# A change to a kernel

A Trainium2 kernel in raw Bass for eight cores. Each change is traced through the code before it is run; then its result is given, and at the end why.

## The inputs

From the reference program:

~~~python
D_MODEL = 1024
BATCH = 1
SEQ = 1024
DEPTH = 1
N_POOL_GROUPS = 4
POOL_WINDOWS = (2, 4, 8, 16)
D_POOL = D_MODEL // 2
POOL_GROUP_DIM = D_POOL // N_POOL_GROUPS
HEAD_DIM = 64
D_ATTN = D_MODEL - D_POOL
N_HEADS = D_ATTN // HEAD_DIM
D_MIX = D_POOL + D_ATTN
D_IN = D_POOL + 3 * D_ATTN
D_FF = ((8 * D_MODEL // 3 + 255) // 256) * 256
CONV_WIDTH = 3
Q_BLOCK = 128
N_MOD = 6
EPS = 1e-6
kernel_name = "hybrid_pool_stickbreaking_convffn_adaln"
_drawn_inputs = setup_inputs
def setup_inputs(seed: int = 0) -> dict:
    key = jax.random.key(seed)
    ks = jax.random.split(key, 20)
    f32 = jnp.float32
    n = lambda k, shape, s: jax.random.normal(k, shape, f32) * s
    return {
        "x": n(ks[0], (BATCH, SEQ, D_MODEL), 1.0),
        "c": n(ks[1], (BATCH, D_MODEL), 1.0),
        "ada_w": n(ks[2], (DEPTH, D_MODEL, N_MOD * D_MODEL), 0.5 * D_MODEL ** -0.5),
        "ada_b": n(ks[3], (DEPTH, N_MOD * D_MODEL), 0.02),
        "norm1_g": 1.0 + n(ks[4], (DEPTH, D_MODEL), 0.05),
        "w_in": n(ks[5], (DEPTH, D_MODEL, D_IN), D_MODEL ** -0.5),
        "pool_w": n(ks[6], (DEPTH, N_POOL_GROUPS, POOL_GROUP_DIM, POOL_GROUP_DIM), POOL_GROUP_DIM ** -0.5),
        "pool_b": n(ks[7], (DEPTH, N_POOL_GROUPS, POOL_GROUP_DIM), 0.02),
        "pool_scale": 1.0 + n(ks[8], (DEPTH, D_POOL), 0.1),
        "q_norm_g": 1.0 + n(ks[9], (DEPTH, HEAD_DIM), 0.05),
        "k_norm_g": 1.0 + n(ks[10], (DEPTH, HEAD_DIM), 0.05),
        "attn_out_g": 1.0 + n(ks[11], (DEPTH, N_HEADS, HEAD_DIM), 0.05),
        "w_out": n(ks[12], (DEPTH, D_MIX, D_MODEL), D_MIX ** -0.5),
        "norm2_g": 1.0 + n(ks[13], (DEPTH, D_MODEL), 0.05),
        "w_up": n(ks[14], (DEPTH, D_MODEL, 2 * D_FF), D_MODEL ** -0.5),
        "conv_w": n(ks[15], (DEPTH, CONV_WIDTH, 2 * D_FF), CONV_WIDTH ** -0.5),
        "conv_b": n(ks[16], (DEPTH, 2 * D_FF), 0.02),
        "w_down": n(ks[17], (DEPTH, D_FF, D_MODEL), D_FF ** -0.5),
    }
def setup_inputs(seed=0):
    import zlib
    import numpy as np
    out = dict(_drawn_inputs(seed))
    spreads = {}
    factors = {'norm1_g': 3.821,
     'pool_b': 8.0,
     'pool_scale': 3.098,
     'q_norm_g': 8.0,
     'k_norm_g': 8.0,
     'attn_out_g': 5.294,
     'norm2_g': 3.852,
     'conv_b': 8.0}
    for name, (base, spread) in spreads.items():
        noise = np.random.default_rng([zlib.crc32(name.encode()), seed]).standard_normal(out[name].shape)
        drawn = base * np.exp(spread * noise) if base else spread * noise
        out[name] = __import__('jax').numpy.asarray(drawn.astype(out[name].dtype))
    for name, factor in factors.items():
        out[name] = (out[name] * factor).astype(out[name].dtype)
    return out
~~~

## The kernel

This version passes the check below. Parts that the changes do not touch are left out, as marked.

~~~python
from contextlib import ExitStack
import numpy as np
import concourse.bass as bass
from concourse import mybir
F32 = mybir.dt.float32
F32R = mybir.dt.float32r
BF16 = mybir.dt.bfloat16
ALU = mybir.AluOpType
ACT = mybir.ActivationFunctionType
AXIS = mybir.AxisListType
P = 128
CORES = 8
S = 1024
D = 1024
KT = D // P
DP = 512
GROUPS = 4
POOL_WINDOWS = (2, 4, 8, 16)
HEADS, HD = 8, 64
PAIRS = HEADS * HD // P
DFF = 2816
FT = DFF // P
NB = S // P
CONV_HALO = 2
HALO = 18
RUN = P // 2
HQ, SEG = RUN + CONV_HALO, RUN + HALO
Q, OWN = 2 * HQ, 2 * SEG
QOFF = HALO - CONV_HALO
EPS = 1e-6
MASKED = -1e30
CH = 1024
HALF = 512
STEPS = NB + 1
MIXED = (1, 2, 3)
FIRST_IN = 4
MASKED_STEPS = 6
UH = HEADS // 2
UC = UH * HQ
NU = 2
SCALE1, SHIFT1, GATE1, SHIFT2, SCALE2, GATE2 = range(6)
ADA_ORDER = (1, 0, 2, 3, 4, 5)
QUARTERS, GATE2_STEPS = 4, 3
KEYS_FIRST, VALUES_FIRST = (1, 2, 3, 4, 0), 3
EARLY = len(KEYS_FIRST)
X_ORDER = (1, 2, 0, 3, 4, 5, 6, 7)
X_NTH = {b: n + 1 for n, b in enumerate(X_ORDER)}
K_NTH = {b: n + 1 for n, b in enumerate(KEYS_FIRST + (5, 6, 7))}
KBUFS = 5
XBUFS = 5
X_HOME = {**{b: (b, XBUFS + b) for b in range(EARLY)}, 5: (0, 1), 6: (3, 2), 7: (4, XBUFS + 4)}
UNITS = (("k", 5), ("k", 6), ("k", 7), ("v", 5), ("v", 6), ("v", 7))
FILL = [(kind, b, k) for kind, b in UNITS for k in range(KT)]
FILL_TO = {1: (4, 8), 2: (11, 15), 3: (19, 22), 4: (26, 29), 5: (33, 36), 6: (40, 44), 7: (48, 48)}
POOL_IN = 1
DOWN_LAG = 2
SUMS_BEFORE = ((16, 17, 18), (19,))
SUMS_IN = tuple(tuple(range(a, b)) for a, b in ((20, 22), (22, 24), (24, 26), (26, 29), (29, 32), (32, 35), (35, 38), (38, 40), (40, 40)))
OUT_FIRST = 5
GATE2_IN = {6: 0, 9: 1, 12: 2, 15: 3}
FIRST = (("c", KT), ("ident", P))
HEAD = (("scale1_b", KT), ("n1", KT), ("q_g", 1), ("k_g", 1))
PAR = (("of_a", len(MIXED)), ("of_b", len(MIXED)), ("bias_a", len(MIXED)), ("bias_b", len(MIXED)), ("last_a", FIRST_IN),
       ("goes_on", FIRST_IN), ("valid", 1), ("ada_b", 5 * KT), ("n2", KT), ("pool_b", GROUPS), ("pool_s", GROUPS),
       ("out_g", PAIRS), ("conv_w", 3 * 2 * FT), ("conv_b", 2 * FT))
TAB = (("headavg", P), ("tri", P), ("keep", Q), ("invcnt", GROUPS * Q))
TAB2 = (("masks", MASKED_STEPS * HQ),)
def columns_of(fields):
    cols, end = {}, 0
    for name, n in fields:
        cols[name] = slice(end, end + n)
        end += n
    return cols, end
FIRST_COL, FIRST_END = columns_of(FIRST)
PAR_COL, PAR_END = columns_of(PAR)
HEAD_COL, HEAD_END = columns_of(HEAD)
TAB_COL, TAB_END = columns_of(TAB)
TAB2_COL, TAB2_END = columns_of(TAB2)
def weight_stream():
    s = [("ada", 0), ("x", 1), ("wk", 0), ("x", 2), ("ada", 1), ("x", 0), ("ada", 2), ("wk", 1), ("x", 3), ("ada", 3), ("x", 4),
         ("ada", 4), ("wk", 2), ("ada", 5), ("ada", 6), ("wk", 3), ("ada", 7), ("wv", 0), ("ada", 8), ("wv", 1), ("ada", 9),
         ("wv", 2), ("ada", 10), ("wv", 3), ("xr", 0), ("ada", 11), ("xr", 1), ("ada", 12), ("xr", 2), ("xr", 3), ("ada", 13),
         ("xr", 4), ("ada", 14), ("ada", 15)]
    s += [("q", j) for j in range(KT // 2)] + [("u", g) for g in range(GROUPS)]
    s += [("ada", n) for n in range(16, 21)] + [("x", 5), ("x", 6), ("xr", 5), ("xr", 6), ("ada", 21), ("x", 7)]
    s += [("ada", 22), ("ada", 23), ("ada", 24), ("xr", 7)]
    s += [("ada", n) for n in range(25, 5 * KT)] + [("out", m) for m in range(KT)]
    for f in range(FT):
        s += [("gate", f), ("val", f), ("down", f)]
        if f % 2 and f < 2 * QUARTERS:
            s += [("gate2", f - 1), ("gate2", f)]
    return s
STREAM = weight_stream()
ROWS_IN = ("x", "xr")
OWN_SLOT = {("xr", 5): 1, ("xr", 6): 0, ("xr", 7): 1, ("ada", 38): 0, ("ada", 39): 1}
RING0 = 5
RING1 = 16
def hybrid_layer(nc, w, cb, head, xb, xr, xo, first, par, tab, tab2, g2b, pw, out):
    with ExitStack() as ctx:
        base = (nc.sbuf_base + 31) // 32 * 32
        top = [base]
        def at(name, shape, dt, off):
            return nc.alloc_sbuf_tensor_at(name, shape, dt, offset=off)
        def take(nbytes):
            off = top[0]
            top[0] = (off + nbytes + 31) // 32 * 32
            assert top[0] <= 229368, top[0]
            return off
        def new(name, shape, dt=F32):
            n = 4 if dt != BF16 else 2
            for d in shape[1:]:
                n *= d
            return at(name, shape, dt, take(n))
# ... lines 114 to 126 left out
        wk_hi, wk_lo, wv_hi, wv_lo = (at(name, [P, KT, HALF], F32R, kv_at + KT * HALF * 4 * j)
                                      for j, name in enumerate(("wk_hi", "wk_lo", "wv_hi", "wv_lo")))
        ring += [at(f"ring{RING0 + j}", [P, CH], F32, kv_at + 4 * CH * j) for j in range(RING1)]
        x_at = take(2 * XBUFS * KT * P * 4)
# ... lines 131 to 184 left out
        ps = ctx.enter_context(nc.psum_tensor("ps", [P, 8, 512], F32))
        KP, VP, KTB, Z0, O0 = 0, 1, 2, 3, 6
        def c_(name, a=0, b=None):
            t, sl = ((head_sb, HEAD_COL[name]) if name in HEAD_COL else (par_sb, PAR_COL[name]) if name in PAR_COL else
                     (tab_sb, TAB_COL[name]) if name in TAB_COL else (first_sb, FIRST_COL[name]))
            return t[:, sl.start + a:(sl.stop if b is None else sl.start + b)]
        def bc(ap, shape, axis):
            return ap.unsqueeze(axis).broadcast_to(shape)
        ident, headavg, tri = c_("ident"), c_("headavg"), c_("tri")
        def sem(name):
            return ctx.enter_context(nc.semaphore(name))
# ... lines 196 to 237 left out
        s_silu, s_ff, s_ffhi, s_fflo = sem("silu_ready"), sem("ff_ready"), sem("ff_hi_ready"), sem("ff_lo_ready")
        s_wdhi, s_wdlo, s_down = sem("wd_hi_ready"), sem("wd_split"), sem("down_used")
        s_fin, s_rows = sem("ffn_gated"), [sem(f"out_quarter{j}_ready") for j in range(QUARTERS)]
# ... lines 241 to 243 left out
        W_SLOT = RING0 + RING1
# ... lines 245 to 266 left out
        def arrived(chunk):
            return s_ring[slot_of[chunk]], fill_of[chunk]
# ... lines 269 to 276 left out
        def raw(chunk, k=None):
            t = ring[slot_of[chunk]]
            return t[:, :] if k is None else t[:, P * k:P * k + P]
        def half_of(kind, k):
            return raw((kind, k // 2))[:, HALF * (k % 2):HALF * (k % 2) + HALF]
        def flat(ap):
            return ap.rearrange("p a b -> p (a b)")
        def uc(g):
            return slice(UC * g, UC * g + UC)
        def zps(t, g):
            return ps[:, Z0 + (NU * t + g) % 3, 0:UC]
        def runs(ap):
            return ap.rearrange("p (r t) -> p r t", r=2)
        def own_rows(ap):
            return runs(ap)[:, :, CONV_HALO:]
        def taken(ap):
            return runs(ap)[:, :, QOFF:]
        def runs_of(t):
            return (0,) if t < MIXED[0] else (1,) if t > MIXED[-1] else (0, 1)
        def unit_ps(kind, b):
            return ps[:, (KP, VP)[UNITS.index((kind, b)) % 2], :]
        def k_ps(b):
            return ps[:, (Z0 + 2, VP, O0, O0 + 1, KP)[b], :] if b < EARLY else unit_ps("k", b)
        def v_ps(b):
            return ps[:, (VP, O0, O0 + 1, KP, VP)[b], :] if b < 5 else unit_ps("v", b)
        def proj_ps(m):
            return ps[:, KP + m // 3, Q * (m % 3):Q * (m % 3) + Q]
        def y_ps(g):
            return ps[:, VP if g < 3 else KP, Q * (g % 3):Q * (g % 3) + Q]
        def quarter(j):
            return slice(256 * j, 256 * j + 256)
        def residual(engine, j):
            cols = quarter(j)
            return engine.tensor_tensor(out_rows[:, cols], out_rows[:, cols], x2_rows[:, cols], ALU.add)
        def x_cols(b):
            return x_raw[b][:, :], flat(x_hi[b][:, :, :]), flat(x_lo[b][:, :, :])
        def up_ps(f, half):
            return ps[:, Z0 + f % 3 if half == 0 else (KTB, O0, O0 + 1)[f % 3], 0:Q]
        gate2_tile = {j: f for f, j in GATE2_IN.items()}
        def gate2_ps(f):
            return ps[:, (KTB, O0, O0 + 1)[f % 3], 256:512]
        block = ctx.enter_context(nc.Block())
        @block.sync
        def _(sp):
# ... lines 321 to 363 left out
            for j in range(QUARTERS):
                cols = quarter(j)
                sp.wait_ge(s_rows[j], 1)
                sp.dma_start(out[:, cols], out_rows[:, cols]).then_inc(s_out, 16)
            sp.wait_ge(s_out, 16 * QUARTERS)
        @block.gpsimd
# ... lines 370 to 375 left out
            def chained(ins):
                ins.then_inc(s_pool, 1)
                steps[0] += 1
                pool.wait_ge(s_pool, steps[0])
# ... lines 380 to 426 left out
        def _(act):
# ... lines 428 to 433 left out
            def wk_high(k):
                act.wait_ge(*arrived(("wk", k // 2)))
                act.wait_ge(s_gain, k + 1)
                a_.activation(wk_hi[:, k, :], half_of("wk", k), ACT.Identity, scale=gain[:, k:k + 1]).then_inc(s_wkhi, 1)
            def wv_high(k):
                act.wait_ge(*arrived(("wv", k // 2)))
                a_.activation(wv_hi[:, k, :], half_of("wv", k), ACT.Identity, scale=gain[:, k:k + 1]).then_inc(s_wvhi, 1)
            def x_high(b):
                act.wait_ge(s_xin[b], 16)
                if b >= EARLY:
                    act.wait_ge(*{5: (s_used, 1), 6: (s_used, 4), 7: (s_v, 5)}[b])
                src, hi, _ = x_cols(b)
                a_.activation(hi, src, ACT.Identity).then_inc(s_xhi, 1)
            def own_squares():
                act.wait_ge(s_xo, 16)
                a_.activation(sq[:, :, :], x_own[:, :, :], ACT.Square).then_inc(s_sq, 1)
            def own_rstd():
                act.wait_ge(s_ms, 1)
                a_.activation(rstd_own[:, :], ps[:, KTB, 0:OWN], ACT.Ln, bias=EPS, scale=1.0 / D).then_inc(s_msread, 1)
                act.wait_ge(s_msread, 1)
                a_.activation(rstd_own[:, :], rstd_own[:, :], ACT.Exp, scale=-0.5).then_inc(s_rstd, 1)
            def own_tile(k):
                act.wait_ge(s_ownnorm, 1)
                act.wait_ge(s_shift, k + 1)
                n = KT * SHIFT1 + k
                a_.activation(h_own[:, k, :], h_own[:, k, :], ACT.Identity, scale=gain[:, k:k + 1],
                              bias=modc[:, n:n + 1]).then_inc(s_hown, 1)
            def row_rstd(b):
                act.wait_ge(*arrived(("xr", b)))
                a_.activation(raw(("xr", b)), raw(("xr", b)), ACT.Square, accum_out=xss[:, b:b + 1]).then_inc(s_xsq, 1)
                act.wait_ge(s_xsq, b + 1)
                a_.activation(rstd_x[:, b:b + 1], xss[:, b:b + 1], ACT.Ln, bias=EPS, scale=1.0 / D).then_inc(s_rstdln, 1)
                act.wait_ge(s_rstdln, b + 1)
                a_.activation(rstd_x[:, b:b + 1], rstd_x[:, b:b + 1], ACT.Exp, scale=-0.5).then_inc(s_rstdx, 1)
            def shift_row(half):
                act.wait_ge(s_shps, half + 1)
                a_.activation(shift_b[:, HALF * half:HALF * half + HALF], ps[:, KTB, :], ACT.Identity).then_inc(s_shb, 1)
            def query_squares():
                act.wait_ge(s_qk, KT)
                for bank, n, lo in ((Z0, 3 * Q, 0), (Z0 + 1, Q, 3 * Q)):
                    a_.activation(qsq[:, lo:lo + n], ps[:, bank, 0:n], ACT.Square).then_inc(s_qsq, 1)
            def query_rstd():
                for j, (bank, n, lo) in enumerate(((Z0 + 2, 3 * Q, 0), (KTB, Q, 3 * Q))):
                    act.wait_ge(s_qms, j + 1)
                    a_.activation(qsq[:, lo:lo + n], ps[:, bank, 0:n], ACT.Ln, bias=EPS).then_inc(s_qrstd, 1)
                act.wait_ge(s_qrstd, 2)
                a_.activation(qsq[:, :], qsq[:, :], ACT.Exp, scale=-0.5).then_inc(s_qrstd, 1)
            def pooled_input(j, bank, a, b):
                act.wait_ge(s_used, (3, 4)[j])
                a_.activation(u_cols[:, a:b, :], ps[:, bank, 0:(b - a) * OWN].rearrange("p (g t) -> p g t", t=OWN),
                              ACT.Identity).then_inc(s_ucols, 1)
            def key_raw(b):
                act.wait_ge(s_k, K_NTH[b])
                a_.activation(k_rows[b][:, :], k_ps(b), ACT.Identity).then_inc(s_kraw, 1)
            def value_raw(b):
                act.wait_ge(s_v, b + 1)
                a_.activation(v_rows[b][:, :], v_ps(b), ACT.Identity).then_inc(s_vraw, 1)
            def key_squares(b):
                act.wait_ge(s_kev, b + 1)
                if b == 1:
                    act.wait_ge(s_setup, 4)
                if b >= 2:
                    act.wait_ge(s_kturn, b - 1)
                a_.activation(ksq[b % 2][:, :], k_rows[b % KBUFS][:, :], ACT.Square).then_inc(s_ksq, 1)
            def key_rstd(b):
                act.wait_ge(s_ksum, b + 1)
                if b:
                    act.wait_ge(s_kn, b)
                a_.activation(krstd[:, :], ksum[:, :], ACT.Ln, bias=EPS, scale=1.0 / HD).then_inc(s_krstd, 1)
                act.wait_ge(s_krstd, 2 * b + 1)
                a_.activation(krstd[:, :], krstd[:, :], ACT.Exp, scale=-0.5).then_inc(s_krstd, 1)
            def key_cols(b):
                act.wait_ge(s_kturn, b + 1)
                if b >= 2:
                    act.wait_ge(s_z, NU * (b - 1))
                    act.wait_ge(s_kfirst, min(b - 1, FIRST_IN))
                a_.activation(kT[b % 2][:, :], ps[:, KTB, :], ACT.Identity).then_inc(s_kT, 1)
# ... lines 511 to 536 left out
            def later_high(t):
                for g in range(NU):
                    act.wait_ge(s_later, NU * t + g + 1)
                    act.wait_ge(s_e, NU * t + g + 1)
                    scale = c_("goes_on", t, t + 1) if t < FIRST_IN else 1.0
                    a_.activation(later_hi[:, uc(g)], later[:, uc(g)], ACT.Identity, scale=scale).then_inc(s_laterhi, 1)
            x_high(1)
            wk_high(0)
            x_high(2)
            wk_high(1)
            x_high(0)
            wk_high(2)
            x_high(3)
            wk_high(3)
            x_high(4)
            for k in range(4, KT):
                wk_high(k)
            own_squares()
            for k in range(6):
                wv_high(k)
            own_rstd()
            for b in KEYS_FIRST[:4]:
                key_raw(b)
            for k in range(6, KT):
                wv_high(k)
            for k in range(KT):
                if k < EARLY:
                    row_rstd(k)
                own_tile(k)
            for b in range(VALUES_FIRST):
                value_raw(b)
            shift_row(0)
            key_squares(0)
            key_rstd(0)
            value_raw(3)
            shift_row(1)
            key_squares(1)
# ... lines 574 to 630 left out
            def ff_high(f):
                act.wait_ge(s_ff, f + 1)
                if f > DOWN_LAG:
                    act.wait_ge(s_down, f - DOWN_LAG)
                a_.activation(ff_hi[f % (DOWN_LAG + 1)][:, :], ff[f % 2][:, :], ACT.Identity).then_inc(s_ffhi, 1)
            for f in range(FT):
                conv_base(f, 0, up_ps(f, 0), cgate, s_gate)
                if f:
                    ff_high(f - 1)
                act.wait_ge(*arrived(("down", f)))
                if f > DOWN_LAG:
                    act.wait_ge(s_down, f - DOWN_LAG)
                a_.activation(wd_hi[f % (DOWN_LAG + 1)][:, :], raw(("down", f)), ACT.Identity).then_inc(s_wdhi, 1)
                act.wait_ge(s_conv, 2 * f + 1)
                a_.activation(silu[f % 2][:, :], cgate[f % 2][:, :], ACT.Silu).then_inc(s_silu, 1)
# ... lines 646 to 648 left out
        def _(dve):
            v_ = nc.vector
            links = [0]
            def chained(ins):
                ins.then_inc(s_dchain, 1)
                links[0] += 1
                dve.wait_ge(s_dchain, links[0])
            def add_bias(which):
                a = KT * which
                return v_.tensor_tensor(modc[:, a:a + KT], mod_sum[:, a:a + KT], c_("ada_b", a, a + KT), ALU.add)
            def ada_sum(n):
                dve.wait_ge(*arrived(("ada", n)))
                src = raw(("ada", n))
                v_.scalar_tensor_tensor(out=src, in0=src, scalar=1.0, in1=c_row, op0=ALU.mult, op1=ALU.mult,
                                        accum_out=mod_sum[:, n:n + 1]).then_inc(s_adasum, 1)
            def gain_of(k):
                dve.wait_ge(s_adasum, k + 1)
                v_.tensor_scalar(gain[:, k:k + 1], mod_sum[:, k:k + 1], modc[:, k:k + 1], c_("n1", k, k + 1), ALU.add,
                                 ALU.mult).then_inc(s_gain, 1)
            def shift_of(k):
                n = KT * SHIFT1 + k
                dve.wait_ge(s_adasum, n + 1)
                if k == 0:
                    dve.wait_ge(s_par, 16)
                v_.tensor_scalar(modc[:, n:n + 1], mod_sum[:, n:n + 1], c_("ada_b", n, n + 1), None,
                                 ALU.add).then_inc(s_shift, 1)
            def wk_low(k):
                dve.wait_ge(s_wkhi, k + 1)
                v_.scalar_tensor_tensor(out=wk_lo[:, k, :], in0=half_of("wk", k), scalar=gain[:, k:k + 1],
                                        in1=wk_hi[:, k, :].bitcast(F32), op0=ALU.mult,
                                        op1=ALU.subtract).then_inc(s_wklo, 1)
            def wv_low(k):
                dve.wait_ge(s_wvhi, k + 1)
                v_.scalar_tensor_tensor(out=wv_lo[:, k, :], in0=half_of("wv", k), scalar=gain[:, k:k + 1],
                                        in1=wv_hi[:, k, :].bitcast(F32), op0=ALU.mult,
                                        op1=ALU.subtract).then_inc(s_wvlo, 1)
            def x_low(b):
                dve.wait_ge(s_xhi, X_NTH[b])
                src, hi, lo = x_cols(b)
                v_.tensor_tensor(lo, src, hi.bitcast(F32), ALU.subtract).then_inc(s_xlo, 1)
            def shift_product(kind, k):
                n = KT * SHIFT1 + k
                total, done = ((shift_sum[0], s_shk), (shift_sum[1], s_shv))[kind == "wv"]
                dve.wait_ge(s_shift, k + 1)
                if k == 0:
                    ins = v_.tensor_scalar(total[:, :], half_of(kind, k), modc[:, n:n + 1], None, ALU.mult)
                else:
                    dve.wait_ge(done, k)
                    ins = v_.scalar_tensor_tensor(out=total[:, :], in0=half_of(kind, k), scalar=modc[:, n:n + 1],
                                                  in1=total[:, :], op0=ALU.mult, op1=ALU.add)
                ins.then_inc(done, 1)
            def normed_rows(dst, src, b, cols):
                return v_.scalar_tensor_tensor(out=dst, in0=src, scalar=rstd_x[:, b:b + 1], in1=shift_b[:, cols],
                                               op0=ALU.mult, op1=ALU.add)
            def key_rows(b):
                rows = k_rows[b % KBUFS][:, :]
                dve.wait_ge(s_rstdx, b + 1)
                dve.wait_ge(s_shb, 1)
                if 0 < b < EARLY:
                    dve.wait_ge(s_kraw, b)
                    src = rows
                else:
                    dve.wait_ge(s_k, K_NTH[b])
                    if b >= KBUFS:
                        dve.wait_ge(s_kn, b - KBUFS + 1)
                    src = k_ps(b)
                normed_rows(rows, src, b, slice(0, HALF)).then_inc(s_kev, 1)
            def value_rows(b):
                dve.wait_ge(s_rstdx, b + 1)
                dve.wait_ge(s_shb, 2)
                if b < 5:
                    dve.wait_ge(s_vraw, b + 1)
                    src = v_rows[b][:, :]
                else:
                    dve.wait_ge(s_v, b + 1)
                    src = v_ps(b)
                normed_rows(v_rows[b][:, :], src, b, slice(HALF, 2 * HALF)).then_inc(s_vev, 1)
            def key_sums(b):
                dve.wait_ge(s_ksq, b + 1)
                if b:
                    dve.wait_ge(s_krstd, 2 * b)
                v_.tensor_reduce(ksum[:, :], ksq[b % 2][:, :].rearrange("p (h d) -> p h d", d=HD), AXIS.X,
                                 ALU.add).then_inc(s_ksum, 1)
            def key_norm(b):
                dve.wait_ge(s_krstd, 2 * b + 2)
                v_.tensor_tensor(kn[b % 2][:, :].rearrange("p (h d) -> p h d", d=HD),
                                 k_rows[b % KBUFS][:, :].rearrange("p (h d) -> p h d", d=HD),
                                 bc(krstd[:, :], [P, HEADS, HD], 2), ALU.mult).then_inc(s_kn, 1)
# ... lines 737 to 743 left out
            def later_sums(t):
                for g in range(NU):
                    dve.wait_ge(s_loss, NU * t + g + 1)
                    if t == 0:
                        v_.tensor_copy(later[:, uc(g)], loss[:, uc(g)]).then_inc(s_later, 1)
                        continue
                    dve.wait_ge(s_laterlo, NU * (t - 1) + g + 1)
                    scale = c_("goes_on", t - 1, t) if t <= FIRST_IN else 1.0
                    v_.scalar_tensor_tensor(out=later[:, uc(g)], in0=later[:, uc(g)], scalar=scale, in1=loss[:, uc(g)],
                                            op0=ALU.mult, op1=ALU.add).then_inc(s_later, 1)
            def later_low(t):
                for g in range(NU):
                    dve.wait_ge(s_laterhi, NU * t + g + 1)
                    scale = c_("goes_on", t, t + 1) if t < FIRST_IN else 1.0
                    v_.scalar_tensor_tensor(out=later_lo[:, uc(g)], in0=later[:, uc(g)], scalar=scale,
                                            in1=later_hi[:, uc(g)].bitcast(F32), op0=ALU.mult,
                                            op1=ALU.subtract).then_inc(s_laterlo, 1)
# ... lines 761 to 768 left out
            def pick_keys(b):
                dve.wait_ge(s_kT, b + 1)
                pick(kT_first, kT[b % 2], b, s_kfirst)
            def pick_values(b):
                dve.wait_ge(s_vev, b + 1)
                pick(v_first, v_rows[b], b, s_vfirst)
            def mixed_queries(n):
                q = q_mix[n][:, :, :, :].rearrange("p h m t -> p (h m) t")
                a, b = (q_pad[:, :, :, r, :].rearrange("p h m t -> p (h m) t") for r in range(2))
                v_.tensor_scalar(q, a, c_("of_a", n, n + 1), None, ALU.mult).then_inc(s_qmixa, 1)
                dve.wait_ge(s_qmixa, n + 1)
                v_.scalar_tensor_tensor(out=q, in0=b, scalar=c_("of_b", n, n + 1), in1=q, op0=ALU.mult,
                                        op1=ALU.add).then_inc(s_qmix, 1)
            def pool_maps():
                dve.wait_ge(s_y, 1)
                for g in range(GROUPS):
                    v_.tensor_scalar(mix[:, g, :], y_ps(g), c_("pool_b", g, g + 1), c_("pool_s", g, g + 1), ALU.add,
                                     ALU.mult).then_inc(s_mixp, 1)
            def gate2_quarter(j, f):
                cols = quarter(j)
                if j == 0:
                    dve.wait_ge(s_g2b, 16)
                v_.tensor_tensor(gate2_b[:, cols], gate2_ps(f), gate2_b[:, cols], ALU.add).then_inc(s_g2, 1)
            def padded_queries():
                dve.wait_ge(s_qrstd, 3)
                dve.wait_ge(s_setup, 1)
                dve.wait_ge(s_fill, 3)
                for bank, n, m in ((Z0, 3, 0), (Z0 + 1, 1, 3)):
                    for par in range(2):
                        rows = slice(HD * par, HD * par + HD)
                        v_.scalar_tensor_tensor(out=q_pad[rows, par, m:m + n, :, :].rearrange("p m r t -> p (m r t)"),
                                                in0=ps[rows, bank, 0:n * Q], scalar=qk_gain[rows, :],
                                                in1=qsq[rows, Q * m:Q * (m + n)],
                                                op0=ALU.mult, op1=ALU.mult).then_inc(s_qpad, 1)
            def scale_of(k):
                ada_sum(k)
                gain_of(k)
# ... lines 806 to 825 left out
            for k in range(5, KT):
                scale_of(k)
                if k > 5:
                    wk_low(k - 1)
            ada_sum(KT)
            shift_of(0)
            wk_low(KT - 1)
# ... lines 833 to 837 left out
            for k in range(1, KT):
                ada_sum(KT + k)
                shift_of(k)
                if k + 2 < KT:
# ... lines 842 to 851 left out
                    v_.tensor_copy(ident_b[:, :], ident).then_inc(s_setup, 1)
                if k == 5:
                    dve.wait_ge(s_tab2, 16)
                    v_.tensor_copy(flat(mask_b[:, :, :]), tab2_sb[:, TAB2_COL["masks"]]).then_inc(s_setup, 1)
            for k in range(3):
                shift_product("wv", k)
            key_rows(0)
            shift_product("wv", 3)
            key_sums(0)
            shift_product("wv", 4)
            key_norm(0)
            for k in range(5, KT):
                shift_product("wv", k)
            key_rows(1)
            key_rows(2)
            key_sums(1)
            key_rows(3)
            key_norm(1)
            for n in SUMS_BEFORE[0]:
                ada_sum(n)
            for b in range(VALUES_FIRST):
                value_rows(b)
            padded_queries()
            key_rows(4)
            value_rows(3)
            dve.wait_ge(s_qpad, 4)
            for n in range(2):
                mixed_queries(n)
            for n in SUMS_BEFORE[1]:
                ada_sum(n)
            for t in range(STEPS):
                if t:
                    later_low(t - 1)
                losses(t)
                if t == 8:
                    pool_maps()
                if t + 1 < STEPS:
                    later_sums(t)
                if t < 3:
                    x_low(t + 5)
                if t < 6:
                    key_sums(t + 2)
                if t == 0:
                    value_rows(4)
                elif t in (2, 3, 4):
                    key_rows(t + 3)
                elif t in (5, 6, 7):
                    value_rows(t)
                if t < 6:
                    key_norm(t + 2)
                if t == 1:
                    dve.wait_ge(s_z, NU * MIXED[0] + NU)
                    mixed_queries(2)
                if t < FIRST_IN:
                    pick_keys(t)
                    pick_values(t)
                for n in SUMS_IN[t]:
                    ada_sum(n)
            dve.wait_ge(s_adasum, 5 * KT)
            dve.wait_ge(s_osq, 1)
# ... lines 912 to 916 left out
            for p in range(PAIRS):
                dve.wait_ge(s_orstd, 2 * (p // 2) + 2)
                v_.scalar_tensor_tensor(out=mix[:, GROUPS + p, :], in0=ps[:, O0 + p // 2, Q * (p % 2):Q * (p % 2) + Q],
                                        scalar=c_("out_g", p, p + 1), in1=osq[:, Q * p:Q * p + Q], op0=ALU.mult,
                                        op1=ALU.mult).then_inc(s_mixo, 1)
# ... lines 922 to 927 left out
            def shifted(k):
                sl = slice(Q * k, Q * k + Q)
                dve.wait_ge(s_h2a, k + 1)
                col = KT * SHIFT2 + k
                v_.scalar_tensor_tensor(out=h2[:, sl], in0=h2[:, sl], scalar=modc[:, col:col + 1], in1=c_("keep"),
                                        op0=ALU.add, op1=ALU.mult).then_inc(s_h2, 1)
            dve.wait_ge(s_rstd2, 2)
            for k in range(KT):
                sl = slice(Q * k, Q * k + Q)
                v_.scalar_tensor_tensor(out=h2[:, sl], in0=x2T[:, sl], scalar=gain[:, KT + k:KT + k + 1], in1=rstd2[:, :],
                                        op0=ALU.mult, op1=ALU.mult).then_inc(s_h2a, 1)
# ... lines 939 to 941 left out
            def taps(f, half, dst):
                d, src = dst[f % 2], up_ps(f, half)
                dve.wait_ge(s_cbase, 2 * f + half + 1)
                if half and f in GATE2_IN:
                    gate2_quarter(GATE2_IN[f], f)
                for j in (1, 0):
                    col = 2 * FT * j + FT * half + f
                    ins = v_.scalar_tensor_tensor(out=runs(d[:, :]), in0=runs(src)[:, :, j:j + RUN],
                                                  scalar=c_("conv_w", col, col + 1), in1=runs(d[:, :]), op0=ALU.mult, op1=ALU.add)
# ... lines 951 to 955 left out
            def ff_low(f):
                dve.wait_ge(s_ffhi, f + 1)
                j = f % (DOWN_LAG + 1)
                if f > DOWN_LAG:
                    dve.wait_ge(s_down, f - DOWN_LAG)
                v_.tensor_tensor(ff_lo[j][:, :], ff[f % 2][:, :], ff_hi[j][:, :].bitcast(F32),
                                 ALU.subtract).then_inc(s_fflo, 1)
            for f in range(FT):
                taps(f, 0, cgate)
                if f:
                    ff_low(f - 1)
                dve.wait_ge(s_wdhi, f + 1)
                j = f % (DOWN_LAG + 1)
                v_.tensor_tensor(wd_lo[j][:, :], raw(("down", f)), wd_hi[j][:, :].bitcast(F32),
                                 ALU.subtract).then_inc(s_wdlo, 1)
                taps(f, 1, cval)
                dve.wait_ge(s_silu, f + 1)
                dve.wait_ge(s_conv, 2 * f + 2)
                if f >= 2:
                    dve.wait_ge(s_fflo, f - 1)
                v_.tensor_tensor(ff[f % 2][:, :], silu[f % 2][:, :], cval[f % 2][:, :], ALU.mult).then_inc(s_ff, 1)
            ff_low(FT - 1)
            dve.wait_ge(s_g2, 4)
            dve.wait_ge(s_xrows, 2)
            def gated(j):
                h, lo = divmod(256 * j, 512)
                dve.wait_ge(s_down, (FT - 1, FT + 1)[h])
                v_.tensor_tensor(out_rows[:, quarter(j)], ps[:, KP + h, lo:lo + 256], gate2_b[:, quarter(j)],
                                 ALU.mult).then_inc(s_fin, 1)
            gated(0)
            gated(1)
            dve.wait_ge(s_fin, 2)
            residual(v_, 1).then_inc(s_rows[1], 1)
            gated(2)
            gated(3)
            dve.wait_ge(s_fin, 4)
            residual(v_, 3).then_inc(s_rows[3], 1)
        @block.tensor
        def _(pe):
            t_ = nc.tensor
            def zero(bank, n):
                return t_.matmul(ps[:, bank, 0:n], zeros_b[:, 0:P], zeros_b[:, 0:n], start=True, stop=True)
            def add(dst, lhsT, rhs):
                return t_.matmul(dst, lhsT, rhs, start=False, stop=True, skip_group_check=True)
            def own_mean_squares():
                pe.wait_ge(s_fill, 2)
                pe.wait_ge(s_sqsum, 1)
                t_.matmul(ps[:, KTB, 0:OWN], ones[:, :], sq_sum[:, :], start=True, stop=True).then_inc(s_ms, 1)
            def gate2_rows(j, f):
                pe.wait_ge(s_g2sum, GATE2_STEPS * (j + 1))
                return t_.matmul(gate2_ps(f), ones[:, :], acc[j % 2][:, 0, :], start=True, stop=True, skip_group_check=True)
            def column_tile(dst, chunk, moving):
                pe.wait_ge(*arrived(chunk))
                for k in range(KT):
                    mm = t_.matmul(dst, raw(chunk, k), moving(k), start=(k == 0), stop=(k == KT - 1))
                return mm
            def pooled_input(g):
                dst = ps[:, O0 + g // 3, OWN * (g % 3):OWN * (g % 3) + OWN]
                column_tile(dst, ("u", g), lambda k: h_own[:, k, :]).then_inc(s_used, 1)
            def products(b, k, dst, w_hi, w_lo):
                hi, lo = x_hi[b][:, k, :], x_lo[b][:, k, :]
                t_.matmul(dst, hi, w_hi[:, k, :], start=(k == 0), stop=False)
                t_.matmul(dst, hi, w_lo[:, k, :], start=False, stop=False)
                return t_.matmul(dst, lo, w_hi[:, k, :], start=False, stop=(k == KT - 1))
            def keys(b, k):
                pe.wait_ge(s_wklo, k + 1)
                if k == 0:
                    pe.wait_ge(s_xlo, X_NTH[b])
                    if b >= EARLY:
                        pe.wait_ge(*{5: (s_vraw, 4), 6: (s_vraw, 5), 7: (s_kev, 6)}[b])
                mm = products(b, k, k_ps(b), wk_hi, wk_lo)
                if k == KT - 1:
                    mm.then_inc(s_k, 1)
            def values(b, k):
                pe.wait_ge(s_wvlo, k + 1)
                if k == 0:
                    pe.wait_ge(s_xlo, X_NTH[b])
                    pe.wait_ge(*((s_kraw, b + 1) if b < 4 else {4: (s_vraw, 1), 5: (s_kev, 7), 6: (s_kev, 8), 7: (s_vev, 6)}[b]))
                mm = products(b, k, v_ps(b), wv_hi, wv_lo)
                if k == KT - 1:
                    mm.then_inc(s_v, 1)
            def fill(steps):
                for kind, b, k in steps:
                    (keys if kind == "k" else values)(b, k)
            def queries(k):
                pe.wait_ge(s_hown, k + 1)
                pe.wait_ge(*arrived(("q", k // 2)))
                for m in range(PAIRS):
                    mm = add(ps[:, Z0 + m // 3, Q * (m % 3):Q * (m % 3) + Q], half_of("q", k)[:, P * m:P * m + P],
                             taken(h_own[:, k, :]))
                mm.then_inc(s_qk, 1)
            def shift_row(half):
                pe.wait_ge(*((s_shk, s_shv)[half], KT))
                pe.wait_ge(*((s_msread, s_shb)[half], 1))
                t_.matmul(ps[:, KTB, :], ones[:, :], shift_sum[half][:, :], start=True, stop=True).then_inc(s_shps, 1)
            def query_means():
                pe.wait_ge(s_avg, 16)
                for j, (dst, n, lo) in enumerate(((Z0 + 2, 3 * Q, 0), (KTB, Q, 3 * Q))):
                    pe.wait_ge(s_qsq, j + 1)
                    pe.wait_ge(*((s_kev, 1) if j == 0 else (s_shb, 2)))
                    t_.matmul(ps[:, dst, 0:n], headavg, qsq[:, lo:lo + n], start=True, stop=True).then_inc(s_qms, 1)
            def turn_keys(b):
                pe.wait_ge(s_kn, b + 1)
# ... lines 1059 to 1093 left out
            def outputs(t):
# ... lines 1095 to 1101 left out
                for h in range(HEADS):
                    p, rows = h // 2, slice(HD * (h % 2), HD * (h % 2) + HD)
                    mm = add(ps[rows, O0 + p // 2, Q * (p % 2) + HQ * a:Q * (p % 2) + HQ * b], v[:, HD * h:HD * h + HD],
                             attn[:, h, a:b, :].rearrange("p r t -> p (r t)"))
                mm.then_inc(s_av, 1)
            def project(m, es):
                if 0 in es:
                    pe.wait_ge(*arrived(("out", m)))
                for e in es:
                    mm = add(proj_ps(m), raw(("out", m), e), mix[:, e, :])
                return mm
            pe.wait_ge(s_fill, 1)
            pe.wait_ge(s_cb, 16)
            for j, bank in enumerate((KTB, KP)):
                t_.matmul(ps[:, bank, :], ones[0:1, :], c_line[:, HALF * j:HALF * j + HALF], start=True, stop=True).then_inc(s_cps, 1)
            pe.wait_ge(s_fill, 2)
            zero(Z0, 3 * Q)
            zero(Z0 + 1, Q)
            for k in range(2):
                for b in (1, 2):
                    keys(b, k)
            for k in range(2):
                keys(0, k)
            for b in (1, 2, 0):
                keys(b, 2)
            for k in range(3):
                keys(3, k)
            for b in (1, 2, 0, 3):
                keys(b, 3)
            for k in range(4):
                keys(4, k)
            for k in range(4, KT):
                if k == KT - 1:
                    own_mean_squares()
                for b in KEYS_FIRST:
                    keys(b, k)
            for k in range(KT):
                for b in range(VALUES_FIRST):
                    values(b, k)
            for k in range(3):
                values(3, k)
            shift_row(0)
            for k in range(3, KT):
                values(3, k)
            for k in range(6):
                queries(k)
            shift_row(1)
            for k in range(6, KT):
                queries(k)
            pe.wait_ge(s_vraw, 3)
            pooled_input(0)
            query_means()
            pooled_input(1)
            turn_keys(0)
            pooled_input(2)
            pe.wait_ge(s_setup, 4)
            pe.wait_ge(s_qpad, 4)
            scores(0)
# ... lines 1160 to 1181 left out
            pe.wait_ge(s_vev, NB)
            for g in range(GROUPS):
                mm = t_.matmul(y_ps(g), wpool[:, g, :], taken(u_cols[:, g, :]), start=True, stop=True)
            mm.then_inc(s_y, 1)
            exponents(NB)
            pe.wait_ge(s_mixp, GROUPS)
            zero(KP, 3 * Q)
            zero(VP, 3 * Q)
            pe.wait_ge(s_kT, NB)
            zero(KTB, 2 * Q)
            project(0, range(GROUPS))
            outputs(NB)
            for m in range(1, 5):
                project(m, range(GROUPS))
            for j in range(2):
                pe.wait_ge(s_osq, j + 1)
                t_.matmul(ps[:, Z0 + j, 0:2 * Q], headavg, osq[:, 2 * Q * j:2 * Q * j + 2 * Q], start=True,
                          stop=True).then_inc(s_oms, 1)
            for m in range(5, KT):
                project(m, range(GROUPS))
            pe.wait_ge(s_mixo, 2)
            for m in range(KT):
                project(m, (GROUPS, GROUPS + 1))
            pe.wait_ge(s_mixo, PAIRS)
            for m in range(KT):
                project(m, (GROUPS + 2, GROUPS + 3)).then_inc(s_proj, 1)
            for m in range(KT):
                pe.wait_ge(s_sq2, m + 1)
                mm = t_.matmul(ps[:, Z0 + 2, 0:Q], ones[:, :], sq2[:, Q * m:Q * m + Q], start=(m == 0), stop=(m == KT - 1))
            mm.then_inc(s_ms2, 1)
            for m in range(KT):
                for r in range(2):
                    mm = t_.matmul(ps[RUN * r:RUN * r + RUN, O0 + m // 4, P * (m % 4):P * (m % 4) + P],
                                   x2T[:, Q * m + HQ * r + CONV_HALO:Q * m + HQ * r + HQ], ident, start=(m % 4 == 0),
                                   stop=True, skip_group_check=True)
                if m % 4 == 3:
                    mm.then_inc(s_xturn, 1)
            def up(f, half):
                chunk = (("gate", "val")[half], f)
                dst = up_ps(f, half)
                if f >= 3:
                    pe.wait_ge(s_conv, 2 * f - 5 + half)
                elif half and f:
                    pe.wait_ge(s_xrows, f)
                mm = column_tile(dst, chunk, lambda k: h2[:, Q * k:Q * k + Q])
                if half and f in GATE2_IN:
                    mm = gate2_rows(GATE2_IN[f], f)
                mm.then_inc(s_gate if half == 0 else s_val, 1)
            def down(f, halves=range(2)):
                pe.wait_ge(s_wdlo, f + 1)
                pe.wait_ge(s_ffhi, f + 1)
                parts = ((ff_hi, wd_hi), (ff_hi, wd_lo), (ff_lo, wd_hi))
                for h in halves:
                    for j, (a, b) in enumerate(parts):
                        n = f % (DOWN_LAG + 1)
                        if j == 2:
                            pe.wait_ge(s_fflo, f + 1)
                        mm = t_.matmul(ps[:, KP + h, :], a[n][:, :], b[n][:, 512 * h:512 * h + 512],
                                       start=(f == 0 and j == 0), stop=(f == FT - 1 and j == 2))
                    if h or f == FT - 1:
                        mm.then_inc(s_down, 1)
            for kind in ("gate", "val"):
                pe.wait_ge(*arrived((kind, 0)))
            for k in range(KT):
                pe.wait_ge(s_h2, k + 1)
                for half, (kind, ready) in enumerate((("gate", s_gate), ("val", s_val))):
                    mm = t_.matmul(up_ps(0, half), raw((kind, 0), k), h2[:, Q * k:Q * k + Q], start=(k == 0),
                                   stop=(k == KT - 1))
                    if k == KT - 1:
                        mm.then_inc(ready, 1)
            for f in range(1, FT):
                up(f, 0)
                up(f, 1)
                if f >= DOWN_LAG:
                    down(f - DOWN_LAG)
            for h in range(2):
                for f in range(FT - DOWN_LAG, FT):
                    down(f, (h,))
def tiles(a, k):
    return np.ascontiguousarray(a.reshape(k, P, -1).transpose(1, 0, 2))
def lay_out(i):
    ada, w_in, w_out, w_up, w_dn = (np.asarray(i[n])[0] for n in ("ada_w", "w_in", "w_out", "w_up", "w_down"))
    def chunk(kind, n):
        if kind == "ada":
            vector, tile = divmod(n, KT)
            lo = D * ADA_ORDER[vector] + P * tile
            return ada[:, lo:lo + P].T
        if kind == "gate2":
            j, half = divmod(n, 2)
            lo = D * ADA_ORDER[GATE2] + 256 * j
            return tiles(ada[512 * half:512 * half + 512, lo:lo + 256], 4)
        if kind in ("q", "wk", "wv"):
            lo = DP + HALF * ("q", "wk", "wv").index(kind)
            return tiles(w_in[2 * P * n:2 * P * n + 2 * P, lo:lo + HALF], 2)
        if kind == "down":
            return w_dn[P * n:P * n + P, :]
        src, lo = {"u": (w_in, P * n), "out": (w_out, P * n), "gate": (w_up, P * n), "val": (w_up, DFF + P * n)}[kind]
        return tiles(src[:, lo:lo + P], KT)
    w = np.stack([chunk(*c).reshape(P, CH) for c in STREAM if c[0] not in ROWS_IN])
    col = lambda a: np.asarray(a).reshape(-1, P).T
    ada_b = np.asarray(i["ada_b"])[0].reshape(6, D)
    r = np.arange(P)[:, None]
    par, tab = (np.zeros((P, end), np.float32) for end in (PAR_END, TAB_END))
    fill = {
        "tri": np.where(r >= r.T, -1.0, 0.0), "headavg": (r // HD == r.T // HD) / float(HD),
        "ada_b": np.concatenate([col(ada_b[v]) for v in ADA_ORDER[:5]], 1),
        "n2": col(i["norm2_g"]), "pool_b": col(i["pool_b"]), "pool_s": col(i["pool_scale"]),
        "out_g": col(i["attn_out_g"]), "conv_w": col(i["conv_w"]), "conv_b": col(i["conv_b"]),
    }
    for name, a in fill.items():
        dst, cols = (par, PAR_COL) if name in PAR_COL else (tab, TAB_COL)
        dst[:, cols[name]] = a
    g2b = np.ascontiguousarray(np.broadcast_to(ada_b[ADA_ORDER[GATE2]], (P, D)))
    head = np.concatenate([col(ada_b[ADA_ORDER[SCALE1]]), col(i["norm1_g"]), np.tile(np.asarray(i["q_norm_g"])[0], 2)[:, None],
                           np.tile(np.asarray(i["k_norm_g"])[0], 2)[:, None]], 1)
    cb = np.ascontiguousarray(np.asarray(i["c"]).reshape(1, D))
    pw = np.ascontiguousarray(np.asarray(i["pool_w"])[0].transpose(1, 0, 2))
    first = np.concatenate([col(i["c"]), np.eye(P, dtype=np.float32)], 1)
    return w, cb, head, first, par, tab, g2b, pw
# ... lines 1301 to 1304 left out
    cols = np.concatenate([np.zeros((D, HALO), np.float32), xT], 1)
    xb = np.stack([tiles(xT[:, P * b:P * b + P], KT).reshape(P, CH) for b in block_of[:NB]])
    xr = np.stack([np.ascontiguousarray(xT[:, P * b:P * b + P].T) for b in block_of[:NB]])
# ... lines 1308 to 1324 left out
def build_program(nc):
    n_w = sum(c[0] not in ROWS_IN for c in STREAM)
    shapes = {"w": (n_w, P, CH), "cb": (1, D), "head": (P, HEAD_END), "xb": (NB, P, CH), "xr": (NB, P, D), "xo": (P, KT, OWN),
              "first": (P, FIRST_END), "par": (P, PAR_END), "tab": (P, TAB_END), "tab2": (P, TAB2_END), "g2b": (P, D), "pw": (P, GROUPS, P)}
    aps = [nc.dram_tensor(name, shape, F32, kind="ExternalInput").ap() for name, shape in shapes.items()]
    out = nc.dram_tensor("rows", (P, D), F32, kind="ExternalOutput").ap()
    hybrid_layer(nc, *aps, out)
# ... lines 1332 to 1338 left out
        xb, xr, xo, par_n, tab_n, tab2 = core_arrays(n, xT, par, tab)
# ... lines 1340 to 1347 left out
~~~

## The check

Each version is built for the chip and then run in the instruction-level simulator with its race detector on. The run must end, and the outputs must be finite and agree with the reference within bounds. A version can fail by a data race, a semaphore race, a deadlock, NaN or inf, wrong values, a read of memory that it has not written, or a refusal by the build. The simulator fills memory that was never written with NaN and refuses most reads of bytes that still belong to an earlier tile.

## Change 1, to the kernel above

~~~diff
--- before.py
+++ after.py
@@ -54,8 +54,9 @@
 FILL_TO = {1: (4, 8), 2: (11, 15), 3: (19, 22), 4: (26, 29), 5: (33, 36), 6: (40, 44), 7: (48, 48)}
 POOL_IN = 1
 DOWN_LAG = 2
-SUMS_BEFORE = ((16, 17, 18), (19,))
-SUMS_IN = tuple(tuple(range(a, b)) for a, b in ((20, 22), (22, 24), (24, 26), (26, 29), (29, 32), (32, 35), (35, 38), (38, 40), (40, 40)))
+SUMS_BEFORE = ((16, 17), (18,))
+SUMS_BESIDE = (19, 20)
+SUMS_IN = tuple(tuple(range(a, b)) for a, b in ((21, 22), (22, 24), (24, 26), (26, 28), (28, 31), (31, 34), (34, 37), (37, 38), (38, 40)))
 OUT_FIRST = 5
 GATE2_IN = {6: 0, 9: 1, 12: 2, 15: 3}
 FIRST = (("c", KT), ("ident", P))
@@ -81,8 +82,8 @@
          ("ada", 4), ("wk", 2), ("ada", 5), ("ada", 6), ("wk", 3), ("ada", 7), ("wv", 0), ("ada", 8), ("wv", 1), ("ada", 9),
          ("wv", 2), ("ada", 10), ("wv", 3), ("xr", 0), ("ada", 11), ("xr", 1), ("ada", 12), ("xr", 2), ("xr", 3), ("ada", 13),
          ("xr", 4), ("ada", 14), ("ada", 15)]
-    s += [("q", j) for j in range(KT // 2)] + [("u", g) for g in range(GROUPS)]
-    s += [("ada", n) for n in range(16, 21)] + [("x", 5), ("x", 6), ("xr", 5), ("xr", 6), ("ada", 21), ("x", 7)]
+    s += [("q", j) for j in range(KT // 2)] + [("u", g) for g in range(3)]
+    s += [("ada", n) for n in range(16, 19)] + [("u", 3)] + [("ada", n) for n in range(19, 21)] + [("x", 5), ("x", 6), ("xr", 5), ("xr", 6), ("ada", 21), ("x", 7)]
     s += [("ada", 22), ("ada", 23), ("ada", 24), ("xr", 7)]
     s += [("ada", n) for n in range(25, 5 * KT)] + [("out", m) for m in range(KT)]
     for f in range(FT):
@@ -554,8 +555,9 @@
             own_squares()
             for k in range(6):
                 wv_high(k)
+            key_raw(KEYS_FIRST[0])
             own_rstd()
-            for b in KEYS_FIRST[:4]:
+            for b in KEYS_FIRST[1:4]:
                 key_raw(b)
             for k in range(6, KT):
                 wv_high(k)
@@ -864,21 +866,22 @@
                 shift_product("wv", k)
             key_rows(1)
             key_rows(2)
+            for n in SUMS_BEFORE[0]:
+                ada_sum(n)
             key_sums(1)
             key_rows(3)
             key_norm(1)
-            for n in SUMS_BEFORE[0]:
+            for n in SUMS_BEFORE[1]:
                 ada_sum(n)
-            for b in range(VALUES_FIRST):
+            for b in range(2):
                 value_rows(b)
             padded_queries()
-            key_rows(4)
-            value_rows(3)
+            value_rows(2)
             dve.wait_ge(s_qpad, 4)
             for n in range(2):
                 mixed_queries(n)
-            for n in SUMS_BEFORE[1]:
-                ada_sum(n)
+            key_rows(4)
+            value_rows(3)
             for t in range(STEPS):
                 if t:
                     later_low(t - 1)
@@ -889,11 +892,13 @@
                     later_sums(t)
                 if t < 3:
                     x_low(t + 5)
+                if t == 0:
+                    for n in SUMS_BESIDE:
+                        ada_sum(n)
+                    value_rows(4)
                 if t < 6:
                     key_sums(t + 2)
-                if t == 0:
-                    value_rows(4)
-                elif t in (2, 3, 4):
+                if t in (2, 3, 4):
                     key_rows(t + 3)
                 elif t in (5, 6, 7):
                     value_rows(t)
@@ -979,7 +984,7 @@
             dve.wait_ge(s_xrows, 2)
             def gated(j):
                 h, lo = divmod(256 * j, 512)
-                dve.wait_ge(s_down, (FT - 1, FT + 1)[h])
+                dve.wait_ge(s_down, (FT - 1, FT - 1, FT, FT + 1)[j])
                 v_.tensor_tensor(out_rows[:, quarter(j)], ps[:, KP + h, lo:lo + 256], gate2_b[:, quarter(j)],
                                  ALU.mult).then_inc(s_fin, 1)
             gated(0)
@@ -1131,17 +1136,17 @@
             for k in range(4):
                 keys(4, k)
             for k in range(4, KT):
-                if k == KT - 1:
-                    own_mean_squares()
-                for b in KEYS_FIRST:
+                for n, b in enumerate(KEYS_FIRST):
+                    if k == KT - 1 and n == 3:
+                        own_mean_squares()
                     keys(b, k)
             for k in range(KT):
                 for b in range(VALUES_FIRST):
                     values(b, k)
-            for k in range(3):
+            for k in range(6):
                 values(3, k)
             shift_row(0)
-            for k in range(3, KT):
+            for k in range(6, KT):
                 values(3, k)
             for k in range(6):
                 queries(k)
@@ -1227,18 +1232,19 @@
                 if half and f in GATE2_IN:
                     mm = gate2_rows(GATE2_IN[f], f)
                 mm.then_inc(s_gate if half == 0 else s_val, 1)
-            def down(f, halves=range(2)):
+            def down(f, halves=range(2), quarters=(slice(0, 512),), last=True):
                 pe.wait_ge(s_wdlo, f + 1)
                 pe.wait_ge(s_ffhi, f + 1)
                 parts = ((ff_hi, wd_hi), (ff_hi, wd_lo), (ff_lo, wd_hi))
                 for h in halves:
-                    for j, (a, b) in enumerate(parts):
-                        n = f % (DOWN_LAG + 1)
-                        if j == 2:
-                            pe.wait_ge(s_fflo, f + 1)
-                        mm = t_.matmul(ps[:, KP + h, :], a[n][:, :], b[n][:, 512 * h:512 * h + 512],
-                                       start=(f == 0 and j == 0), stop=(f == FT - 1 and j == 2))
-                    if h or f == FT - 1:
+                    for cols in quarters:
+                        for j, (a, b) in enumerate(parts):
+                            n = f % (DOWN_LAG + 1)
+                            if j == 2:
+                                pe.wait_ge(s_fflo, f + 1)
+                            mm = t_.matmul(ps[:, KP + h, cols], a[n][:, :], b[n][:, 512 * h + cols.start:512 * h + cols.stop],
+                                           start=(f == 0 and j == 0), stop=(f == FT - 1 and j == 2))
+                    if last:
                         mm.then_inc(s_down, 1)
             for kind in ("gate", "val"):
                 pe.wait_ge(*arrived((kind, 0)))
@@ -1254,9 +1260,11 @@
                 up(f, 1)
                 if f >= DOWN_LAG:
                     down(f - DOWN_LAG)
-            for h in range(2):
+            for f in range(FT - DOWN_LAG, FT):
+                down(f, (0,), last=(f == FT - 1))
+            for cols in (slice(0, 256), slice(256, 512)):
                 for f in range(FT - DOWN_LAG, FT):
-                    down(f, (h,))
+                    down(f, (1,), (cols,), f == FT - 1)
 def tiles(a, k):
     return np.ascontiguousarray(a.reshape(k, P, -1).transpose(1, 0, 2))
 def lay_out(i):
~~~

### Trace

1. The diff, in its order.
- `SUMS_BEFORE`, new `SUMS_BESIDE`, `SUMS_IN`: which `ada_sum(n)` runs at which point on Vector.
- `weight_stream`: `("u", 3)` moves behind ada 16..18.
- Scalar: `key_raw(KEYS_FIRST[0])` moves ahead of `own_rstd()`.
- Vector prologue: sums 16, 17 go before `key_sums(1)`, and 18 after `key_norm(1)`. `value_rows(2)` follows `padded_queries()`, and `key_rows(4)`, `value_rows(3)` follow `mixed_queries`.
- Vector loop, t = 0: sums 19, 20 and `value_rows(4)` go before `key_sums(2)`.
- `gated(j)`: thresholds on `s_down` become (21, 21, 22, 23).
- Tensor: `own_mean_squares` moves to between keys of k = 7, and `shift_row(0)` to after `values(3, 5)`.
- `down`: gains `quarters` and `last`. Its increment condition changes, and so does the tail order. Banks KP (0) and VP (1), semaphore `s_down`.

2. Sums. Vector runs 16, 17, then 18, then 19, 20, then 21; 22, 23; 24, 25; 26, 27; 28..30; 31..33; 34..36; 37; 38, 39. The order stays ascending and each index appears once, so `s_adasum` ends at 40 and `dve.wait_ge(s_adasum, 5 * KT)` is met. The stream still lists ada in ascending order. Its slot assignment and release code is left out, so the place of `("u", 3)` is judged only by order: ada 18 is consumed before `padded_queries`, and u 3 now follows it. Nothing printed closes a cycle there.

3. `key_raw(1)` before `own_rstd`. It waits for `s_k >= K_NTH[1] = 1`, raised by `keys(1, 7)`. Could Tensor be stuck in front of it? In trip k = 7 it now runs keys 1, 2, 3 and then `own_mean_squares`, which waits on `s_sqsum`. The squares behind that sum, `sq`, are written by `own_squares()`, which Scalar issues before `key_raw(1)`. `own_rstd` waits for `s_ms`, raised after keys 1, 2, 3. Keys 4 and 0 need only `s_wklo`, already at 8 for k = 7. No cycle appears. The banks for b = 1, 2, 3 are VP, O0, O0+1, while the mean squares use KTB.

4. `shift_row(0)` on Tensor waits for `s_shk` at 8 and `s_msread` at 1. `s_shk` comes from products over `wk`, and `own_rstd` precedes the value copies on Scalar. Scalar does `value_raw(0..2)` before `shift_row(0)`, and these need `s_v` 1..3, raised earlier on Tensor. `value_raw(3)` comes after it and needs `values(3, 7)`, which follows on Tensor. Consistent; `values(3)` accumulates in KP while the shift goes to KTB.

5. Vector prologue. Does `padded_queries` need `value_rows(2)`? It waits for `s_qrstd >= 3`, `s_setup`, `s_fill`. Tensor's `query_means` waits for `s_kev >= 1` and `s_shb >= 2`, neither of which is `s_vev`. The order of `s_kev` (0, 1, 2, 3, 4) and of `s_vev` (0, 1, 2, 3, 4) is unchanged, so counted waits keep their meaning. At t = 0, `value_rows(4)` waits for `s_vraw >= 5` before `key_sums(2)` raises `s_ksum` to 3. Whether Scalar issues `value_raw(4)` before `key_rstd(2)` lies in left-out lines; this stays open and is not guessed.

6. `s_down` in the old code. The increment ran under `if h or f == FT - 1`. For f = 0..19 only h = 1 raised it, giving 20. The tail gave: (f = 20, h = 0) none, (21, 0) 21, (20, 1) 22, (21, 1) 23. The old thresholds 21 and 23 match exactly.

7. `s_down` in the new code. The lines are `for h in halves:`, inside it `for cols in quarters:`, and at the same level as the latter `if last:` then `mm.then_inc(s_down, 1)`. The increment is therefore inside the h loop. The main loop calls `down(f - DOWN_LAG)` with the defaults `halves=range(2)`, `last=True`. Trip f = 0: h = 0 raises it to 1, h = 1 to 2. Trip f = 10: h = 0 gives 21, h = 1 gives 22. Trip f = 19: 40. Tail: `down(20, (0,), last=False)` none, `down(21, (0,))` 41, then 42 and 43 for the two column halves of bank VP.

8. Do the ring waits break from this? Scalar at trip f waits for `s_down >= f - 2` before `wd_hi[f % 3]`, whose last reader is `down(f - 3)`. At f = 10 that is 8, reached after `down(3)` although `down(7)` is the reader. But Tensor's order is `up(f-1)`, `down(f-3)`, `up(f, 0)`, and the Trainium skill's TensorE page says matmuls start and complete in program order. Vector's `taps(f, 0)` and Scalar's `conv_base(f, 0, up_ps(f, 0), ..., s_gate)` work on the result of `up(f, 0)`; the body of `conv_base` is left out, but an effective gate wait there would cover these buffers. For f = 21 the reader of slot 0 is `down(18)`, issued before `up(21, 0)`. These places may survive by that other chain.

9. `gated(0)` has no such second chain. Before it, Vector does `ff_low(21)`, which raises `s_fflo` to 22, then waits for `s_g2 >= 4` (last quarter at f = 15) and `s_xrows >= 2`, both old. Then comes `dve.wait_ge(s_down, 21)`. That was met by `down(10)` with h = 0. Since the up products of f = 21 are complete before their taps, `down(18)` is complete too, so `s_down` is at least 38. All thresholds 21, 21, 22, 23 are already passed.

10. What is Tensor doing then? `down(21, (0,))` has, at j == 2, `pe.wait_ge(s_fflo, f + 1)` = 22, the very increment from `ff_low(21)`. Its third matmul writes `ps[:, KP, 0:512]` only after that. `gated(0)` reads `ps[:, KP, 0:256]` right behind the same increment. No semaphore orders the two. The same holds for `gated(2)`, `gated(3)`, which read VP while `down(20, (1,), ...)` and `down(21, (1,), ...)` have yet to write it. The PSUM page states that a Tensor write and a Vector read of one bank and quadrant at once is a collision; it is also a read before the sum is whole.

11. The remaining tail: column slices 0:256 and 256:512 give weight columns 512..767 and 768..1023, with `start` false for f >= 20 and widths within one bank. By the written bits the accumulation would continue on the chip.

12. Weighing. The surplus of `s_down` leaves the final reads of KP and VP unordered against the last matmuls on every schedule. Missing terms in the sums would also give wrong values, but the unordered access is what the detector meets first. The hidden Scalar order at t = 0 is only a possible deadlock. The forecast is a data race on the PSUM bank KP between `gated` and `down(21)`.

Verdict before the run: it fails with a data race (chance of passing: 3 in 100).

### Result

The version failed with a data race.

~~~text
PsumBankConflict: PSUM bank conflict (core 0): DVE READ(ps) and the earlier PE WRITE(ps) both use PSUM bank 0, partitions 0-31, and nothing orders them: the earlier instruction is PE instruction #1238 and engine DVE is only synchronized with PE instructions through #1228.
Prior Instruction I-4112 :  PE Matmult wait:S[ff_hi_ready]>=22 out=[dt.float32@ps_set:[[4096, 128], [1, 512]]] in=[dt.float32r@wd_hi0_186_set:[[1024, 128], [1, 512]], dt.float32r@ff_hi0_200_set:[[128, 128], [1, 128]]] start_tensor_calc=False stop_tensor_calc=False tile_size=(128, 128) tile_position=(0, 0) 
Current Instruction I-2366 : DVE TensorTensor wait:S[down_used]>=21 out=[dt.float32@out_rows_184_set:[[1024, 128], [1, 256]]] in=[dt.float32@ps_set:[[4096, 128], [1, 256]], dt.float32@gate2_b_176_set:[[1024, 128], [1, 256]]] op=AluOpType.mult  update:S[ffn_gated]++1
~~~

## Why change 1 failed

Another version passed the same check. Against the failing version:

~~~diff
--- before.py
+++ after.py
@@ -984,7 +984,7 @@
             dve.wait_ge(s_xrows, 2)
             def gated(j):
                 h, lo = divmod(256 * j, 512)
-                dve.wait_ge(s_down, (FT - 1, FT - 1, FT, FT + 1)[j])
+                dve.wait_ge(s_down, (FT - 1, FT + 1)[h])
                 v_.tensor_tensor(out_rows[:, quarter(j)], ps[:, KP + h, lo:lo + 256], gate2_b[:, quarter(j)],
                                  ALU.mult).then_inc(s_fin, 1)
             gated(0)
@@ -1232,19 +1232,18 @@
                 if half and f in GATE2_IN:
                     mm = gate2_rows(GATE2_IN[f], f)
                 mm.then_inc(s_gate if half == 0 else s_val, 1)
-            def down(f, halves=range(2), quarters=(slice(0, 512),), last=True):
+            def down(f, halves=range(2)):
                 pe.wait_ge(s_wdlo, f + 1)
                 pe.wait_ge(s_ffhi, f + 1)
                 parts = ((ff_hi, wd_hi), (ff_hi, wd_lo), (ff_lo, wd_hi))
                 for h in halves:
-                    for cols in quarters:
-                        for j, (a, b) in enumerate(parts):
-                            n = f % (DOWN_LAG + 1)
-                            if j == 2:
-                                pe.wait_ge(s_fflo, f + 1)
-                            mm = t_.matmul(ps[:, KP + h, cols], a[n][:, :], b[n][:, 512 * h + cols.start:512 * h + cols.stop],
-                                           start=(f == 0 and j == 0), stop=(f == FT - 1 and j == 2))
-                    if last:
+                    for j, (a, b) in enumerate(parts):
+                        n = f % (DOWN_LAG + 1)
+                        if j == 2:
+                            pe.wait_ge(s_fflo, f + 1)
+                        mm = t_.matmul(ps[:, KP + h, :], a[n][:, :], b[n][:, 512 * h:512 * h + 512],
+                                       start=(f == 0 and j == 0), stop=(f == FT - 1 and j == 2))
+                    if h or f == FT - 1:
                         mm.then_inc(s_down, 1)
             for kind in ("gate", "val"):
                 pe.wait_ge(*arrived((kind, 0)))
@@ -1260,11 +1259,9 @@
                 up(f, 1)
                 if f >= DOWN_LAG:
                     down(f - DOWN_LAG)
-            for f in range(FT - DOWN_LAG, FT):
-                down(f, (0,), last=(f == FT - 1))
-            for cols in (slice(0, 256), slice(256, 512)):
+            for h in range(2):
                 for f in range(FT - DOWN_LAG, FT):
-                    down(f, (1,), (cols,), f == FT - 1)
+                    down(f, (h,))
 def tiles(a, k):
     return np.ascontiguousarray(a.reshape(k, P, -1).transpose(1, 0, 2))
 def lay_out(i):
~~~

The message names the wait `down_used >= 21` before `gated(0)` and the first matmul of `down(21, (0,), ...)`, which writes bank 0.

The new `down` replaces `if h or f == FT - 1:` by `if last:`, inside `for h in halves:`. Calls from the main loop use both halves with `last=True`, so each adds 2 to `s_down`, where the old code added 1. After `down(19)` the count is 40 instead of 20, and the tail brings it to 41, 42 and 43. The thresholds 21, 21, 22, 23 still assume 20. Count 21 is already met by the first half of `down(10)`.

`gated(0)` is then held only by older work, while `down(21, (0,), ...)` still adds its products. Its third matmul waits for `s_fflo` 22, raised by Vector just before.

The repair's hunk 2 restores the increment condition. Hunks 1 and 3 restore the matching thresholds and tail: `down(21, (0,))` raises 21 and `down(21, (1,))` raises 23. This orders the reads and cures the fault.

The deciding rule, that a wait must be met only by the producer's count where no other chain orders the pair, follows from the code. The PSUM page makes a chip run harmful too: a Tensor write and a Vector read on one bank and quadrant collide, and the sum may be unfinished. Not run on a chip.

The trace in hindsight. Steps 6 and 7 decided it: 20 against 40 increments before the tail, then 41, 42, 43. Steps 9 and 10 carried this to `gated(0)`. 

The message names the first matmul of `down(21, (0,), ...)`. Step 10 argued from the third, an equally unordered write to the same bank.

The passing version keeps the moved sums, the moved `("u", 3)`, the earlier `key_raw` and the moved `value_rows(4)`. Its pass therefore settles in the simulator the open doubts of steps 2 and 5, which rested on left-out lines. Step 8's chain through the left-out `conv_base` was not tested by that pass, since the old increments return.

To carry over. When a change rewrites the condition under which a shared helper increments a semaphore, recount the increments of every caller, the steady loop and its default arguments included, and compare the total with each absolute threshold waited for.
